# A change to a kernel

A Trainium2 kernel in raw Bass. Each change is traced through the code before it is run; then its result is given, and at the end why.

## The inputs

From the reference program:

~~~python
D_MODEL = 1024
BATCH = 1
SEQ = 1024
DEPTH = 1
CHUNK = 64
HEAD_DIM = 64
A_HEADS = 8
A_KV_HEADS = 2
A_GROUP = A_HEADS // A_KV_HEADS
WINDOW = 128
WINDOW_CHUNKS = WINDOW // CHUNK
BAND = WINDOW_CHUNKS * CHUNK
B_HEADS = 4
B_V_DIM = 2 * HEAD_DIM
Q_BLOCK = 128
A_Q = A_HEADS * HEAD_DIM
A_KV = A_KV_HEADS * HEAD_DIM
B_QK = B_HEADS * 2 * HEAD_DIM
B_V = B_HEADS * B_V_DIM
D_MIX = A_Q + B_V
D_IN = A_Q + 2 * A_KV + 2 * B_QK + B_V
SPLITS = [A_Q, A_Q + A_KV, A_Q + 2 * A_KV, A_Q + 2 * A_KV + B_QK, A_Q + 2 * A_KV + 2 * B_QK]
N_BUCKETS = 32
MAX_DISTANCE = 128
D_FF = 2816
CONV_WIDTH = 3
D_PLE = 256
NEG_INF = -1e30
EPS = 1e-6
kernel_name = 'hybrid_swa_sink_diffattn_convffn_block'
_drawn_inputs = setup_inputs
def setup_inputs(seed: int = 0) -> dict:
    key = jax.random.key(seed)
    ks = jax.random.split(key, 20)
    f32 = jnp.float32
    nrm = lambda k, shp, sc: jax.random.normal(k, shp, f32) * sc
    return {
        'x': nrm(ks[0], (BATCH, SEQ, D_MODEL), 1.0),
        'p': nrm(ks[1], (DEPTH, BATCH, SEQ, D_PLE), 1.0),
        'w_in': nrm(ks[2], (DEPTH, D_MODEL, D_IN), D_MODEL ** -0.5),
        'w_out': nrm(ks[3], (DEPTH, D_MIX, D_MODEL), D_MIX ** -0.5),
        'sinks': nrm(ks[4], (DEPTH, A_HEADS), 0.5),
        'lambda_q': nrm(ks[5], (DEPTH, 2, HEAD_DIM), 0.1),
        'lambda_k': nrm(ks[6], (DEPTH, 2, HEAD_DIM), 0.1),
        'subln_gain': 1.0 + nrm(ks[7], (DEPTH, B_V_DIM), 0.02),
        'rel_bias': nrm(ks[8], (N_BUCKETS, A_HEADS + B_HEADS), 0.5),
        'norm_mix': 1.0 + nrm(ks[9], (DEPTH, D_MODEL), 0.02),
        'norm_ffn': 1.0 + nrm(ks[10], (DEPTH, D_MODEL), 0.02),
        'norm_ple': 1.0 + nrm(ks[11], (DEPTH, D_MODEL), 0.02),
        'w_ffn_in': nrm(ks[12], (DEPTH, D_MODEL, 2 * D_FF), D_MODEL ** -0.5),
        'conv_w': nrm(ks[13], (DEPTH, CONV_WIDTH, D_FF), CONV_WIDTH ** -0.5),
        'conv_b': nrm(ks[14], (DEPTH, D_FF), 0.01),
        'w_ffn_out': nrm(ks[15], (DEPTH, D_FF, D_MODEL), D_FF ** -0.5),
        'w_ple': nrm(ks[16], (DEPTH, D_PLE, D_MODEL), D_PLE ** -0.5),
        'w_ple_gate': nrm(ks[17], (DEPTH, D_MODEL, D_MODEL), D_MODEL ** -0.5),
        'norm_final': 1.0 + nrm(ks[18], (D_MODEL,), 0.02),
    }
def setup_inputs(seed=0):
    import zlib
    import numpy as np
    out = dict(_drawn_inputs(seed))
    spreads = {}
    factors = {'sinks': 64.0,
     'subln_gain': 5.159,
     'norm_mix': 2.819,
     'norm_ffn': 4.352,
     'norm_ple': 64.0,
     'conv_b': 25.338,
     'norm_final': 8.444}
    for name, (base, spread) in spreads.items():
        noise = np.random.default_rng([zlib.crc32(name.encode()), seed]).standard_normal(out[name].shape)
        drawn = base * np.exp(spread * noise) if base else spread * noise
        out[name] = __import__('jax').numpy.asarray(drawn.astype(out[name].dtype))
    for name, factor in factors.items():
        out[name] = (out[name] * factor).astype(out[name].dtype)
    return out
~~~

## The kernel

This version passes the check below. Parts that the changes do not touch are left out, as marked.

~~~python
import math
from contextlib import ExitStack
import numpy as np
import concourse.bass as bass
from concourse import mybir
F32 = mybir.dt.float32
F32R = mybir.dt.float32r
ALU = mybir.AluOpType
ACT = mybir.ActivationFunctionType
AX = mybir.AxisListType
P = 128
D = 1024
SEQ = 1024
KD = D // P
NT = SEQ // P
CHUNK = 64
NCH = SEQ // CHUNK
HD = 64
AH, AKV, BH = 8, 2, 4
NB, MAXD = 32, 128
DFF = 2816
NF = DFF // P
DPLE = 256
KP = DPLE // P
EPS = 1e-6
LAMBDA_INIT = 0.8 - 0.6 * math.exp(-0.3 * 0)
Q_SCALE = HD ** -0.5
QA0, KA0, VA0 = 0, 512, 640
QB0, KB0, VB0 = 768, 1280, 1792
HALF = 512
REL0 = 255
NREL = 384
FAR_BUCKET = NB // 2 - 1
LOWEST = -3.0e38
HIGHEST = 3.0e38
MASKED = 1e30
SPLIT3 = ((0, 0), (0, 1), (1, 0))
def bucket_one_hot():
    rel = np.arange(NREL) - REL0
    nb = NB // 2
    n = np.abs(rel)
    exact = nb // 2
    nf = np.maximum(n, 1).astype(np.float32)
    large = exact + (np.log(nf / np.float32(exact)) / np.float32(math.log(MAXD / exact))
                     * np.float32(nb - exact)).astype(np.int32)
    large = np.minimum(large, nb - 1)
    bucket = np.where(rel > 0, nb, 0) + np.where(n < exact, n, large)
    return (bucket[None, :] == np.arange(NB)[:, None]).astype(np.float32)
def build(nc, x, p, w_in, w_out, sinks, lambda_q, lambda_k, subln_gain, rel_bias, norm_mix, norm_ffn,
# ... lines 50 to 52 left out
    early = ExitStack()
    attn = ExitStack()
    late = ExitStack()
    def sb(stack, name, shape, dt=F32):
        return stack.enter_context(nc.sbuf_tensor(name, shape, dt))
    sems = {}
    def sem(name):
        sems[name] = ctx.enter_context(nc.semaphore(name))
        return sems[name]
    first = ExitStack()
    act_t = sb(first, "act_t", [P, 2, KD, SEQ], F32R)
    first.close()
    act_f = sb(ctx, "act_f", [P, 2 * KD * SEQ])
    ident = sb(ctx, "ident", [P, P])
    cols = sb(ctx, "cols", [P, 4 * NF])
    stat = sb(ctx, "stat", [P, 64])
    ps = ctx.enter_context(nc.psum_tensor("ps", [P, 8, HALF], F32))
    psf = ps[:, :, :].rearrange("p b n -> p (b n)")
    k_a = sb(attn, "k_a", [P, 2, SEQ], F32R)
    v_a = sb(attn, "v_a", [P, 2 * NT, 2, P], F32R)
    w_raw = sb(attn, "w_raw", [P, KD, P])
    wq = sb(attn, "wq", [P, 12 * D], F32R)
    w_sl = wq[:, 0:4 * D].rearrange("p (s l k n) -> p s l k n", s=2, l=2, k=KD)
    qk = wq[:, 4 * D:12 * D].rearrange("p (s u l n) -> p s u l n", s=2, u=2, l=2)
    v_b = sb(attn, "v_b", [P, NT, BH, 2 * P], F32R)
    small = sb(attn, "small", [P, 64])
    sinkt = sb(attn, "sinkt", [P, 8])
    lamt = sb(attn, "lamt", [P, 8])
    farc = sb(attn, "farc", [P, BH])
    x_in = sb(early, "x_in", [P, 2, D])
    xs0 = sb(early, "xs0", [P, 2, D])
    g_mix = sb(early, "g_mix", [P, D])
    wv_raw = sb(early, "wv_raw", [P, 2, KD, P])
    prow = sb(early, "prow", [P, P])
    oneh = sb(early, "oneh", [NB, NREL])
    relb = sb(early, "relb", [NB, AH + BH])
    brow = sb(early, "brow", [AH + BH, NREL])
    lqk = sb(early, "lqk", [P, 4, HD])
    sink_row = sb(early, "sink_row", [P, AH])
    early.close()
    e_t = sb(attn, "e_t", [P, 2, 2, SEQ])
    a_t = sb(attn, "a_t", [P, 2, SEQ], F32R)
    bias_b = sb(attn, "bias_b", [P, BH, 2 * P])
    bias_a = sb(attn, "bias_a", [P, 2, 2, P])
    g_sub = sb(attn, "g_sub", [P, P])
    o_sb = sb(attn, "o_sb", [P, 2, P])
    o_t = sb(attn, "o_t", [P, P])
    mst = sb(attn, "mst", [P, 2, 2, P], F32R)
    attn.close()
    mst_a = a_t[:, :, HALF:2 * HALF]
    y_t = [bias_a[:, 0, 0, :], bias_a[:, 0, 1, :]]
    sq_out = bias_a[:, 1, 0, :]
    wv = wq[:, 2 * D:12 * D].rearrange("p (l k n) -> p l k n", l=2, k=KD)
    V_CUT = 3 * P
    raws = [wv_raw[:, 0], wv_raw[:, 1], w_raw[:, :, :],
            xs0[:, 1, :].rearrange("p (k n) -> p k n", k=KD), wv_raw[:, 0]]
    q_a = wq[:, 4 * D:12 * D].rearrange("p (s l c u q) -> p s l c u q", s=2, l=2, c=NCH, u=2)
    raw = sb(late, "raw", [P, 3, D])
    h = sb(late, "h", [P, NT, D])
    wbuf = sb(late, "wbuf", [P, 16 * D], F32R)
    xs = sb(late, "xs", [P, 2, D])
    g_ffn = sb(late, "g_ffn", [P, D])
    a_buf = sb(late, "a_buf", [P, D + 8])
    conv = sb(late, "conv", [P, D])
    gel = sb(late, "gel", [P, D])
    more = sb(late, "more", [P, 2 * D + HALF], F32R)
    late.close()
    other = ExitStack()
    raw_f = sb(other, "raw_f", [P, 3 * D])
    hx = sb(other, "hx", [P, NT, D], F32R)
    wbuf_f = sb(other, "wbuf_f", [P, 16 * D])
    rest_f = sb(other, "rest_f", [P, 6 * D + 8])
    more_f = sb(other, "more_f", [P, 2 * D + HALF])
    other.close()
    def bits(ap):
        return ap.bitcast(F32)
    def wo(k, part):
        if k < 2:
            return act_t[:, part, 2 + k, :]
        at = {4: (0, 1), 5: (2, 3), 6: (4, 5), 2: (11, 12), 3: (13, 14), 7: (10, 15)}[k][part] * D
        return wbuf[:, at:at + D]
    HALF_X = slice(0, HALF), slice(HALF, SEQ)
    t4x = wbuf[:, 6 * D:10 * D].rearrange("p (j n) -> p j n", j=4)
    RING = 9
    ring_at = [more[:, 0:D], more[:, D:2 * D], wbuf[:, 15 * D:16 * D]] + [
        wbuf[:, i * D:(i + 1) * D] for i in range(6)]
    def op(k):
        return ring_at[k % RING].rearrange("p (l n) -> p l n", l=2)
    def w_tile(f, gate):
        s = 2 * (f % 2) + gate
        return raw[:, s, :] if s < 3 else g_ffn[:, :]
    def w_half(f, gate, half):
        return w_tile(f, gate)[:, HALF_X[half]]
    def w_there(eng, f, gate):
        s = 2 * (f % 2) + gate
        eng.wait_ge(raw_loaded[s] if s < 3 else S.gffn_in, (48, 48, 32, 16)[s] + 16 * (f // 2 + 1))
    def blk_there(eng, q, n):
        eng.wait_ge(wv_loaded[q], (16 if q < 5 else 0) + 16 * n)
    def s_tmp(n, f):
        if f == 0 and n <= 2:
            return gel[:, HALF_X[n - 1]]
        return xs[:, (n - 1) // 2, HALF_X[(n - 1) % 2]]
    def u_buf(f):
        return wbuf_f[:, (10 + f % 2) * D:(11 + f % 2) * D]
    def su_buf(n):
        return wbuf_f[:, 12 * D + HALF * (n - 1):12 * D + HALF * n]
    p1_buf, u2_buf = wbuf_f[:, 14 * D:14 * D + HALF], wbuf_f[:, 14 * D + HALF:15 * D]
    u3_buf = more_f[:, 2 * D:2 * D + HALF]
    t_tmp = {1: conv[:, 0:HALF], 2: conv[:, HALF:D], 3: u3_buf, 4: a_buf[:, HALF + 4:D + 4]}
    bank_of = {1: 0, 2: 1, 6: 2, 7: 3, 5: 4, 4: 5, 3: 6}
    order = [(1, 0), (2, 0), (1, 1), (2, 1)] + [(n, f) for f in range(2) for n in (6, 7, 5, 4, 3)]
    order += [(n, f) for f in range(2, NF) for n in (1, 2, 6, 7, 5, 4, 3)]
    NPROD = len(order)
    nth = {o: i for i, o in enumerate(order)}
    NQ = NF // 2
    NSTEP = 7 * NQ
    NFILL = NPROD + 2 * NSTEP
    def user(k):
        return k if k < NPROD else NPROD + (k - NPROD) // 2
    def fills_after(pos):
        return [k for k in range(RING, NFILL) if user(k - RING) == pos]
    x_blk = [[act_f[:, l * KD * SEQ + k * SEQ + HALF * hf:l * KD * SEQ + k * SEQ + HALF * (hf + 1)]
              for l in range(2) for k in range(4 * kh, 4 * kh + 4)] for kh in range(2) for hf in range(2)]
    rest = x_blk[1][3:] + x_blk[2] + x_blk[3]
    misc = [conv[:, 0:HALF], conv[:, HALF:D], gel[:, 0:HALF], gel[:, HALF:D], a_buf[:, 0:HALF]]
    res = {1: x_blk[0] + x_blk[1][0:3],
           5: rest[0:NQ],
           4: rest[NQ:] + misc[0:1],
           3: [wbuf_f[:, 6 * D + HALF * i:6 * D + HALF * (i + 1)] for i in range(8)] + misc[1:4],
           2: [wbuf_f[:, 10 * D + HALF * i:10 * D + HALF * (i + 1)] for i in range(10)] + misc[4:5]}
    B_RES = (1, 3, 4, 1, 5, 2, 3)
    PROD_OF = (1, 2, 3, 6, 5, 7, 4)
    QUADS = (((0, 0), (0, 1), (1, 0), (1, 1)), ((0, 0),), ((0, 1),), ((0, 1), (1, 0), (1, 1)),
             ((0, 1), (1, 1)), ((1, 1), (1, 0)), ((1, 0),))
    added = np.cumsum([4 * len(x) for x in QUADS]).tolist()
    group_bank = ((0, 1, 2, 7), (3, 4, 5, 6))
    def wg_raw(r):
        return act_f[:, (KD + r) * SEQ:(KD + r + 1) * SEQ]
    def wp_raw(k):
        return wbuf_f[:, (6 + KP + k) * D:(7 + KP + k) * D]
    def banks(r):
        return group_bank[r % 2]
    def u_raw(s):
        return raw[:, s % 4 // 2, HALF_X[s % 2]]
    O_TILE = (0, 4, 1, 5, 2, 6, 3, 7)
    turn_no = {(1, 0): 1, (2, 0): 2, (3, 0): 3, (1, 1): 4, (4, 0): 5, (2, 1): 6, (3, 1): 7, (1, 2): 8, (4, 1): 9,
               (2, 2): 10, (3, 2): 11, (1, 3): 12, (4, 2): 13, (2, 3): 14, (3, 3): 15, (4, 3): 16}
    def turn_bank(g, j):
        return 4 if turn_no[g, j] % 2 else 6
    ut = wbuf[:, 10 * D:14 * D].rearrange("p (s l n) -> p s l n", s=2, l=2)
    pt = wbuf[:, 14 * D:15 * D].rearrange("p (s l n) -> p s l n", s=2, l=2)
    wp = wbuf[:, 6 * D:10 * D].rearrange("p (l k n) -> p l k n", l=2, k=KP)
    g_ple, g_fin = g_ffn, raw[:, 2, :]
    p_in = xs[:, 1, :].rearrange("p (s n) -> p s n", s=2)
    u_ops = nc.dram_tensor("u_ops", (7, NQ, P, HALF), F32).ap()
    h_mem = nc.dram_tensor("h_mem", (NT, P, D), F32).ap()
    names = """a_stored ident_ready cols_in cols_t onehot_in brow_t brow_ready brow_out bias_in consts_in
    consts_ready consts_scaled gain_in sq0 ms0 pow0 xs0_ready tr0 xhi0 xlo0 wv_hi wv_lo vproj vhi vlo vshift
    w_loaded w_hi w_lo unit_done unit_hi unit_lo
    a_scores a_logits a_exp a_probs a_turned a_thi a_tlo a_pv a_ohi a_olo
    b_scores b_max b_exp b_diff b_turned b_thi b_tlo b_pv b_part b_sum b_sq b_y b_yturned b_yhi b_ylo
    wo_hi wo_lo mix_c mix_45 mix_23 c_done c_added oproj h_mid sq1 ms1 pow1 xs1_ready tr1 xhi1 xlo1 gffn_in
    t_tok t3_tok op_hi op_lo prod s1 s2 s3 s4 p1_out u2 u4 tap0 c11 c12 c21 c22 conv_done gelu_done
    u_ready su u_st pad_zero t_low h_fin wp_in wg_hi wg_lo gple_in gfin_in sq2 ms2 pow2 xs2_ready tr2 xhi2 xlo2 gate_done pp_done
    sig_done gated h_new sq3 ms3 pow3 o_ready o_stored dve_self act_self pool_self""".split()
    for n in names:
        sem(n)
    S = type("S", (), sems)
    def ring(name, n):
        return [ctx.enter_context(nc.semaphore(f"{name}{k}")) for k in range(n)]
    x_loaded, wv_loaded, p_loaded = ring("x_loaded", 4), ring("wv_loaded", NF // 2), ring("p_loaded", 2)
    raw_loaded = ring("raw_loaded", 3)
    b_stored = ring("b_stored", 2)
    x_again = ring("x_again", NT)
    tiles = [[(KA0, P)]]
    for s in range(2):
        for u in range(2):
            tiles.append([(QA0 + HD * (2 * s + u), HD), (QA0 + HD * (4 + 2 * s + u), HD)])
    for hh in range(BH):
        tiles.append([(QB0 + P * hh, P)])
        tiles.append([(KB0 + P * hh, P)])
    NTILE = len(tiles)
    NUNIT = 2 * NTILE
    FIRST_UNITS = 7
    w_count = np.cumsum([16 * len(t) for t in tiles]).tolist()
    NA, NBS = 2 * NT, BH * NT
    HALVES = 2 * (NUNIT - FIRST_UNITS)
    def a_fill(n):
        return n if n < NA + 2 else None
    def b_fill(n):
        return NA + 2 + n if n < HALVES - NA - 2 else None
    def turned_with(n):
        if n % NT == 0:
            return ()
        ms = (n - 5, n - 4) if n % NT == 1 else (n - 4,)
        return tuple(m for m in ms if 0 <= m < NBS)
    def y_bank(n, m):
        at = 5 * HALF + P * ((n - 1) % NT + 1 if n <= NBS else 0) + P * (m - turned_with(n)[0])
        return psf[:, at:at + P]
    C_ROWS = 2
    C_FROM = 22
    VIA_DRAM = 2 * NT
    def c_units(n):
        if n < C_FROM:
            return ()
        if n < NBS:
            return (n - C_FROM,)
        first = NBS - C_FROM + 2 * (n - NBS)
        return tuple(c for c in (first, first + 1) if c < 2 * NT)
    def c_bank(c):
        return c % 2 if c > NBS - C_FROM else 0
    O_ROWS = (4, 5, 6, 2, 3, 7)
    WO_ORDER = (0, 1) + O_ROWS
    WO_SPLITS = {20: (0,), 21: (1,), 25: (2,), 26: (3,), NBS: (4,), NBS + 2: (5,), NBS + 3: (6,)}
    def mix_dst(m, part):
        hh, i = m // NT, m % NT
        if m < VIA_DRAM:
            return mst[:, m % 2, part, 0:P]
        return act_t[:, part, 4 + hh, i * P:(i + 1) * P]
    def e_a(n):
        return e_t[:, n % 3 // 2, n % 3 % 2, HALF:2 * HALF]
    def first_key(n, c):
        return HD if n % NT == 0 and c == 0 else 0
    def tile_dst(j, half, part):
        sl = slice(HALF * half, HALF * (half + 1))
        if j == 0:
            return k_a[:, part, sl]
        st, u = (j - 1) // 2, (j - 1) % 2
        if st < 2:
            return q_a[:, st, part, NCH // 2 * half:NCH // 2 * (half + 1), u, :]
        return qk[:, st % 2, u, part, sl]
    def unit_src(u):
        src = ps[:, unit_bank(u), :]
        return src.rearrange("p (c q) -> p c q", q=CHUNK) if 1 <= u // 2 <= 4 else src
    def unit_scale(j):
        if j == 0 or (j > 4 and j % 2 == 0):
            return None
        return Q_SCALE if j <= 4 else -Q_SCALE
    def far_view(w):
        return psf[:, HALF:5 * HALF].rearrange("p (m x) -> p m x", m=2)[:, :, 0:w]
    def unit_bank(u):
        return u % 2 if u < FIRST_UNITS else 0
    w_in_v = w_in.rearrange("(k p) n -> p k n", p=P)
    w_fi = w_ffn_in.rearrange("(k p) n -> p k n", p=P)
    def row(v, n):
        return bass.AP(v.tensor, v.offset, [[0, P], [1, n]])
    block = ctx.enter_context(nc.Block())
    @block.sync
    def _(sp):
        sp.dma_start(x_in[:, 0, :], x[0:P, :]).then_inc(x_loaded[0], 16)
        sp.dma_start(g_mix[:, :], row(norm_mix, D)).then_inc(S.gain_in, 16)
        def load_v(r):
            c = VB0 + P * r if r < 4 else VA0
            if r == 4:
                sp.wait_ge(S.wv_lo, 1)
            sp.dma_start(raws[r], w_in_v[:, :, c:c + P]).then_inc(wv_loaded[r], 16)
        load_v(0)
        load_v(1)
        load_v(2)
        load_v(3)
        sp.dma_start(x_in[:, 1, :], x[P:2 * P, :]).then_inc(x_loaded[1], 16)
        sp.dma_start(prow[0:3 * NF, :], conv_w.rearrange("c (f p) -> (c f) p", p=P)).then_inc(S.cols_in, 16)
        sp.dma_start(prow[3 * NF:4 * NF, :], conv_b.rearrange("(f p) -> f p", p=P)).then_inc(S.cols_in, 16)
        sp.dma_start(oneh[:, :], onehot).then_inc(S.onehot_in, 16)
        sp.dma_start(relb[:, :], rel_bias).then_inc(S.onehot_in, 16)
        for j in range(2):
            sp.dma_start(lqk[:, j], row(lambda_q[j], HD)).then_inc(S.consts_in, 16)
            sp.dma_start(lqk[:, 2 + j], row(lambda_k[j], HD)).then_inc(S.consts_in, 16)
        sp.dma_start(sink_row[:, :], row(sinks, AH)).then_inc(S.consts_in, 16)
        sp.dma_start(farc[:, :], row(rel_bias[FAR_BUCKET, AH:AH + BH], BH)).then_inc(S.consts_in, 16)
        load_v(4)
        def load_w(j):
            if j == 0:
                sp.wait_ge(S.wv_lo, 3)
            else:
                sp.wait_ge(S.w_lo, j)
            at = 0
            for c, n in tiles[j]:
                sp.dma_start(w_raw[:, :, at:at + n], w_in_v[:, :, c:c + n]).then_inc(S.w_loaded, 16)
                at += n
        for t in range(2, NT):
            sp.wait_ge(S.xs0_ready, t - 1)
            sp.dma_start(x_in[:, t % 2, :], x[t * P:(t + 1) * P, :]).then_inc(x_loaded[t % 2], 16)
            if t == 2:
                load_w(0)
        sp.wait_ge(S.brow_ready, 1)
        sp.dma_start(bias_rows, bass.AP(brow[:, :].tensor, brow[:, :].offset,
                                        [list(brow[:, :].ap[0]), [0, P], [1, NREL]])).then_inc(S.brow_out, 16)
        load_w(1)
        load_w(2)
        sp.wait_ge(S.xs0_ready, NT)
        sp.wait_ge(S.tr0, NT)
        sp.wait_ge(S.wv_lo, 5)
        sp.wait_ge(S.consts_ready, 1)
        sp.wait_ge(S.brow_out, 16)
        pitch = P * NREL
        for hb in range(BH):
            sp.dma_start(bias_b[:, hb, :],
                         bass.AP(bias_rows.tensor, (AH + hb) * pitch + REL0 - P, [[NREL - 1, P], [1, 2 * P]])
                         ).then_inc(S.bias_in, 16)
        for s in range(2):
            for g in range(2):
                for hh in range(2):
                    sp.dma_start(bias_a[HD * hh:HD * hh + HD, s, g, :],
                                 bass.AP(bias_rows.tensor, (4 * g + 2 * s + hh) * pitch + REL0 - HD,
                                         [[NREL - 1, HD], [1, P]])).then_inc(S.bias_in, 16)
        sp.dma_start(g_sub[:, :], row(subln_gain, P)).then_inc(S.bias_in, 16)
        sp.wait_ge(S.vlo, NT)
        sp.wait_ge(S.vhi, NT)
        sp.dma_start(bits(v_a[HD:P, NT:2 * NT]), bits(v_a[0:HD, 0:NT])).then_inc(S.vshift, 16)
        sp.dma_start(bits(v_a[0:HD, NT + 1:2 * NT]), bits(v_a[HD:P, 0:NT - 1])).then_inc(S.vshift, 16)
        for j in range(3, 6):
            load_w(j)
        for n in range(NA):
            sp.wait_ge(S.a_olo, n + 1)
            sp.dma_start(mix_a[n], bits(mst_a[0:HD])).then_inc(S.a_stored, 16)
            if n % 4 == 0:
                load_w(6 + n // 4)
            if n == NA - 1:
                load_w(10)
        def mix_a_back(kt, done):
            g, st = kt // 2, kt % 2
            for l in range(2):
                for e in range(2):
                    at = P * (2 * g + e)
                    sp.dma_start(bits(act_t[HD * e:HD * e + HD, l, kt, :]).rearrange("d (t q) -> d t q", q=P),
                                 mix_a[st * NT:(st + 1) * NT, :, l, at:at + P].rearrange("t d q -> d t q")
                                 ).then_inc(done, 16)
        def mix_b_back(hh, done):
            for l in range(2):
                sp.dma_start(bits(act_t[:, l, 4 + hh, :]).rearrange("d (i q) -> d i q", q=P),
                             mix_b[hh * NT:(hh + 1) * NT, :, l, :].rearrange("i d q -> d i q")).then_inc(done, 16)
        def residual(t):
            sp.dma_start(h[:, t, :], x[t * P:(t + 1) * P, :]).then_inc(x_again[t], 16)
        def load_wo(j):
            k = WO_ORDER[j]
            if j >= 3:
                sp.wait_ge(S.wo_lo, j - 2)
            sp.dma_start(raw[:, j % 3, :], w_out[k * P:(k + 1) * P, :]).then_inc(raw_loaded[j % 3], 16)
        for n in range(VIA_DRAM):
            sp.wait_ge(S.b_ylo, n + 1)
            sp.dma_start(mix_b[n], bits(mst[:, n % 2])).then_inc(b_stored[n % 2], 16)
            if n in (0, 4):
                load_w(11 + n // 4)
            if n == 10:
                sp.wait_ge(S.a_pv, NA)
                sp.wait_ge(S.a_stored, 16 * NA)
                for j in range(3):
                    load_wo(j)
        sp.wait_ge(S.unit_done, NUNIT)
        mix_a_back(0, S.mix_c)
        mix_a_back(1, S.mix_c)
        sp.wait_ge(S.w_lo, NTILE)
        residual(0)
        residual(1)
        sp.wait_ge(b_stored[0], 16 * (VIA_DRAM // 2))
        sp.wait_ge(b_stored[1], 16 * (VIA_DRAM // 2))
        mix_b_back(0, S.mix_45)
        mix_b_back(1, S.mix_45)
        for t in range(2, NT):
            residual(t)
        for j in range(3, KD):
            load_wo(j)
            if j == 5:
                sp.wait_ge(S.c_done, 2 * NT)
                mix_a_back(2, S.mix_23)
                mix_a_back(3, S.mix_23)
        sp.dma_start(g_ffn[:, :], row(norm_ffn, D)).then_inc(S.gffn_in, 16)
        def load_a(f):
            if f >= 2:
                sp.wait_ge(S.s4, f - 1)
                sp.wait_ge(S.s3, f - 1)
            sp.dma_start(w_tile(f, 0).rearrange("p (k n) -> p k n", k=KD), w_fi[:, :, f * P:(f + 1) * P]
                         ).then_inc(raw_loaded[2 * (f % 2)], 16)
        def load_g(f):
            if f >= 2:
                sp.wait_ge(S.s1, f - 1)
                sp.wait_ge(S.op_lo, nth[4, f - 2] + 1)
            sp.dma_start(w_tile(f, 1).rearrange("p (k n) -> p k n", k=KD), w_fi[:, :, DFF + f * P:DFF + (f + 1) * P]
                         ).then_inc(S.gffn_in if f % 2 else raw_loaded[1], 16)
        def store_u(f):
            q = f // 2
            sp.wait_ge(S.u_ready, f + 1)
            if f % 2 == 0:
                if q >= 1:
                    sp.wait_ge(S.u_st, 112 * q)
                sp.dma_start(u_ops[0, q], u_buf(f)[:, 0:HALF]).then_inc(S.u_st, 16)
            else:
                sp.wait_ge(S.u_st, 112 * q + 16)
                sp.dma_start(u_ops[1, q], u_buf(f)[:, 0:HALF]).then_inc(S.u_st, 16)
                sp.dma_start(u_ops[6, q], u_buf(f)[:, HALF:SEQ]).then_inc(S.u_st, 16)
                sp.wait_ge(S.su, 4 * q + 1)
                sp.dma_start(u_ops[5, q], su_buf(3)).then_inc(S.u_st, 16)
                sp.wait_ge(S.su, 4 * q + 2)
                sp.dma_start(u_ops[4, q], su_buf(1)).then_inc(S.u_st, 16)
                sp.wait_ge(S.su, 4 * q + 3)
                sp.dma_start(u_ops[3, q], su_buf(2)).then_inc(S.u_st, 16)
                sp.wait_ge(S.su, 4 * q + 4)
                sp.dma_start(u_ops[2, q], su_buf(4)).then_inc(S.u_st, 16)
        sp.wait_ge(S.wo_lo, KD)
        load_a(0)
        load_g(0)
        load_a(1)
        for i in range(NT):
            sp.wait_ge(S.h_mid, i + 1)
            sp.dma_start(h_mem[O_TILE[i]], h[:, O_TILE[i], :]).then_inc(x_again[O_TILE[i]], 16)
        sp.wait_ge(S.xs1_ready, NT)
        load_g(1)
        for f in range(2, NF):
# ... lines 462 to 465 left out
        def load_u(s):
            r, q = s // NQ, s % NQ
            if s >= 4:
                sp.wait_ge(S.op_lo, NPROD + 2 * (s - 4) + 1)
            sp.wait_ge(S.u_st, 112 * q + (16 if r == 0 else 112))
            sp.dma_start(u_raw(s), u_ops[r, q]).then_inc(x_loaded[s % 4], 16)
        def load_b(n, q):
            if n >= 3:
                blk_there(sp, q, n - 2)
            f = 2 * q + (n >= 3)
            half = n % 2 if n <= 2 else n - 3
            sp.dma_start(res[n][q], w_ffn_out[f * P:(f + 1) * P, HALF * (1 - half if n <= 2 else half):
                                              HALF * (2 - half if n <= 2 else half + 1)]).then_inc(wv_loaded[q], 16)
        def load_h(t):
            sp.dma_start(h[:, t, :], h_mem[t]).then_inc(x_again[t], 16)
# ... lines 481 to 552 left out
    def _(pool):
# ... lines 554 to 558 left out
        def power(src, dst, ready, done, n):
            pool.wait_ge(ready, n + 1)
            nc.gpsimd.tensor_tensor(dst, src, stat[:, 63:64], ALU.pow).then_inc(done, 1)
# ... lines 562 to 564 left out
        def link(ins):
            chain[0] += 1
            ins.then_inc(S.pool_self, 1)
            pool.wait_ge(S.pool_self, chain[0])
        for n in range(NBS):
            o, st = o_t[:, :], 16 + 3 * (n % 2)
            pool.wait_ge(S.b_part, n + 1)
# ... lines 572 to 583 left out
        def minus(dst, a, b, done):
            nc.gpsimd.tensor_tensor(dst, a, b, ALU.subtract).then_inc(done, 1)
        def plus(dst, a, b, done):
            nc.gpsimd.tensor_tensor(dst, a, b, ALU.add).then_inc(done, 1)
        def s1(f):
            w_there(pool, f, 1)
            if f == 0:
                pool.wait_ge(S.oproj, 1)
            if f == 1:
                pool.wait_ge(S.tr1, turn_no[2, 3])
                pool.wait_ge(S.t_tok, 4)
            if f >= 2:
                pool.wait_ge(S.op_lo, nth[5, f - 1] + 1)
            plus(s_tmp(1, f), w_half(f, 1, 0), w_half(f, 1, 1), S.s1)
        def s3(f):
            w_there(pool, f, 0)
            if f == 0:
                pool.wait_ge(S.tr1, turn_no[2, 3])
                pool.wait_ge(S.t_tok, 4)
                pool.wait_ge(S.t3_tok, 4)
            else:
                pool.wait_ge(S.op_lo, nth[7, f - 1] + 1)
            minus(s_tmp(3, f), w_half(f, 0, 0), w_half(f, 1, 0), S.s3)
# ... lines 607 to 667 left out
    def _(act):
        def copy(dst, src, done, scale=1.0):
            nc.scalar.activation(dst, src, ACT.Copy, scale=scale).then_inc(done, 1)
        def square(src, junk, acc, done):
            nc.scalar.activation(junk, src, ACT.Square, accum_out=acc).then_inc(done, 1)
        def split_v(r):
            act.wait_ge(wv_loaded[r], 16)
            copy(wv[:, 0, :, P * r:P * r + P], raws[r], S.wv_hi)
        def split_w(j):
            act.wait_ge(S.w_loaded, w_count[j])
            if j == 1:
                act.wait_ge(S.vproj, NT)
            if j >= 2:
                act.wait_ge(S.unit_done, 2 * (j - 1))
            copy(w_sl[:, j % 2, 0], w_raw[:, :, :], S.w_hi)
# ... lines 683 to 713 left out
        def unit_hi(u):
            j, half = u // 2, u % 2
            act.wait_ge(S.unit_done, u + 1)
            copy(tile_dst(j, half, 0), unit_src(u), S.unit_hi, unit_scale(j) or 1.0)
# ... lines 718 to 725 left out
        def after_unit(u):
            if u % 2 == 1 and next_w[0] < NTILE:
                split_w(next_w[0])
                next_w[0] += 1
        def b_exps(n):
            pr, w = n % 2, P * (n % NT + 1)
            o = 32 + 16 * pr
            if n >= 2:
                act.wait_ge(S.b_diff, n - 1)
                act.wait_ge(S.b_turned, n - 1)
            for m in range(2):
                at = HALF * (1 + 2 * m)
                act.wait_ge(S.b_max, 2 * n + m + 1)
                nc.scalar.activation(e_t[:, pr, m, 0:w], psf[:, at:at + w], ACT.Exp, scale=-1.0,
                                     bias=small[:, o + 2 + m:o + 3 + m],
                                     accum_out=small[:, o + 8 + m:o + 9 + m]).then_inc(S.b_exp, 1)
        def wo_hi(x):
            act.wait_ge(raw_loaded[x % 3], 16 * (x // 3 + 1))
            if x == 0:
                act.wait_ge(S.unit_done, NUNIT)
            if x == 2:
                act.wait_ge(S.b_scores, 2 * (NBS - NT))
            if x == 4:
                act.wait_ge(S.b_scores, 2 * NBS)
            if x == 5:
                act.wait_ge(S.b_pv, NBS)
            copy(wo(WO_ORDER[x], 0), raw[:, x % 3, :], S.wo_hi)
        def fill_hi(part):
            if part is not None and part % 2 == 1:
                unit_hi(FIRST_UNITS + part // 2)
                after_unit(FIRST_UNITS + part // 2)
# ... lines 757 to 779 left out
        def pending_w(n):
            part = b_fill(n - 1) if n >= 1 else None
            if part is not None and part % 2 == 1:
                after_unit(FIRST_UNITS + part // 2)
        for n in range(NBS + 5):
            if 2 <= n <= NBS + 1:
                act.wait_ge(S.b_turned, n - 1)
            for m in turned_with(n - 1):
# ... lines 788 to 792 left out
                copy(mix_dst(m, 0), y_bank(n - 1, m), S.b_yhi)
            if 2 <= n <= NBS + 1:
                m = n - 2
                w = P * (m % NT + 1)
# ... lines 797 to 801 left out
                copy(a_t[:, 0, 0:w], psf[:, 5 * HALF:5 * HALF + w], S.b_thi)
            if 3 <= n <= NBS + 2:
                m = n - 3
                act.wait_ge(S.b_pv, m + 1)
# ... lines 806 to 811 left out
            pending_w(n)
            if 2 <= n < NBS:
                b_exps(n)
            part = b_fill(n)
            if part is not None and part % 2 == 1:
                unit_hi(FIRST_UNITS + part // 2)
            if 3 <= n <= NBS + 2:
                m = n - 3
                act.wait_ge(S.b_sum, m + 1)
# ... lines 821 to 898 left out
        def pos(n, f):
            act.wait_ge(S.prod, nth[n, f] + 1)
        def fill(n, f):
            for k in fills_after(nth[n, f]):
                op_hi(k)
        def p1_out(f):
            pos(1, f)
            if f >= 1:
                act.wait_ge(S.u2, f)
                act.wait_ge(S.c11, f)
            copy(p1_buf, ps[:, bank_of[1], :], S.p1_out)
        def tap0(f):
            act.wait_ge(S.c12, f + 1)
            nc.scalar.activation(conv[:, :], a_buf[:, 0:SEQ], ACT.Identity, scale=cols[:, f:f + 1],
                                 bias=cols[:, f + 3 * NF:f + 3 * NF + 1]).then_inc(S.tap0, 1)
        def gelu(f):
            act.wait_ge(S.conv_done, f + 1)
            if f >= 1:
                act.wait_ge(S.u_ready, f)
            nc.scalar.activation(gel[:, :], conv[:, :], ACT.Gelu).then_inc(S.gelu_done, 1)
# ... lines 919 to 956 left out
        def wg_split(r):
            if r == 0:
                act.wait_ge(S.t_low, 4 * NQ)
            blk_there(act, r, 5)
            copy(act_t[:, 0, r, :], wg_raw(r), S.wg_hi)
        def wp_split(k):
            act.wait_ge(S.wp_in, 16 * KP)
            act.wait_ge(S.prod, NPROD + NSTEP)
            copy(wp[:, 0, k, :], wp_raw(k), S.wg_hi)
        def ple_norm(t):
            act.wait_ge(S.h_fin, added[3] + t + 1 if t < 4 else added[5] + t - 3)
            if t >= 1:
                act.wait_ge(S.tr2, t)
            square(h[:, t, :], xs[:, 0, :], stat[:, 56 + t % 2:57 + t % 2], S.sq2)
        def ple_hi(t):
            act.wait_ge(S.tr2, t + 1)
            if t >= 2:
                act.wait_ge(S.pp_done, t - 1)
            b = 3 if t < 2 else 0
            nc.scalar.activation(ut[:, t % 2, 0, :], ps[:, b:b + 2, :].rearrange("p b n -> p (b n)"), ACT.Copy)
            copy(pt[:, t % 2, 0, :], ps[:, 5 if t < 2 else 2, 0:DPLE], S.xhi2)
# ... lines 978 to 1010 left out
    def _(dve):
        self_n = [0]
        def link(ins):
            self_n[0] += 1
            ins.then_inc(S.dve_self, 1)
            dve.wait_ge(S.dve_self, self_n[0])
        def low(dst, src, hi, done, scale=None):
            if scale is None:
                ins = nc.vector.tensor_tensor(dst, src, hi.bitcast(F32), ALU.subtract)
            else:
                ins = nc.vector.scalar_tensor_tensor(out=dst, in0=src, scalar=scale, in1=hi.bitcast(F32),
                                                     op0=ALU.mult, op1=ALU.subtract)
            if done is not None:
                ins.then_inc(done, 1)
            return ins
        def mean_eps(src, dst, width, done):
            nc.vector.tensor_scalar(dst, src, 1.0 / width, EPS, ALU.mult, ALU.add).then_inc(done, 1)
        def split_v(r):
            dve.wait_ge(S.wv_hi, r + 1)
            dst = wv[:, :, :, P * r:P * r + P]
            low(dst[:, 1], raws[r], dst[:, 0], S.wv_lo)
        def split_w(j):
            dve.wait_ge(S.w_hi, j + 1)
            low(w_sl[:, j % 2, 1], w_raw[:, :, :], w_sl[:, j % 2, 0], S.w_lo)
# ... lines 1035 to 1079 left out
        def unit_lo(u):
            j, half = u // 2, u % 2
            dve.wait_ge(S.unit_hi, u + 1)
            low(tile_dst(j, half, 1), unit_src(u), tile_dst(j, half, 0), S.unit_lo,
                unit_scale(j))
# ... lines 1085 to 1090 left out
        def after_unit(u):
            if u % 2 == 1 and next_w[0] < NTILE:
                split_w(next_w[0])
                next_w[0] += 1
# ... lines 1095 to 1135 left out
        def wo_low(x):
            dve.wait_ge(S.wo_hi, x + 1)
            low(wo(WO_ORDER[x], 1), raw[:, x % 3, :], wo(WO_ORDER[x], 0), S.wo_lo)
        def c_add(c):
            sl = slice(HALF * (c % 2), HALF * (c % 2 + 1))
            dve.wait_ge(x_again[c // 2], 16)
            dve.wait_ge(S.c_done, c + 1)
            nc.vector.tensor_tensor(h[:, c // 2, sl], ps[:, c_bank(c), :], h[:, c // 2, sl], ALU.add).then_inc(S.c_added, 1)
        def fill_lo(part):
            if part is not None and part % 2 == 1:
                unit_lo(FIRST_UNITS + part // 2)
                after_unit(FIRST_UNITS + part // 2)
# ... lines 1148 to 1194 left out
        def pending_w(n):
            part = b_fill(n - 1) if n >= 1 else None
            if part is not None and part % 2 == 1:
                after_unit(FIRST_UNITS + part // 2)
        for n in range(NBS + 5):
            if 2 <= n <= NBS:
                b_diffs(n - 1)
            if 2 <= n <= NBS + 1:
                m = n - 2
                w = P * (m % NT + 1)
                dve.wait_ge(S.b_thi, m + 1)
                low(a_t[:, 1, 0:w], psf[:, 5 * HALF:5 * HALF + w], a_t[:, 0, 0:w], S.b_tlo)
            for m in turned_with(n - 1):
                dve.wait_ge(S.b_yhi, turned_with(n - 1)[-1] + 1)
                low(mix_dst(m, 1), y_bank(n - 1, m), mix_dst(m, 0), S.b_ylo)
            if 2 <= n < NBS:
                b_logits(n)
            pending_w(n)
# ... lines 1213 to 1219 left out
        def minus(dst, a, b):
            return nc.vector.tensor_tensor(dst, a, b, ALU.subtract)
        def s2(f):
            dve.wait_ge(S.s1, f + 1)
            w_there(dve, f, 0)
            minus(s_tmp(2, f), s_tmp(1, f), w_half(f, 0, 0)).then_inc(S.s2, 1)
        def s4(f):
            if f == 0:
                dve.wait_ge(S.tr1, turn_no[2, 3])
                dve.wait_ge(S.t3_tok, 4)
            dve.wait_ge(S.s2, f + 1)
            minus(s_tmp(4, f), w_half(f, 0, 1), s_tmp(2, f)).then_inc(S.s4, 1)
# ... lines 1232 to 1247 left out
        def x_lo(g, j):
            dve.wait_ge(S.xhi1, turn_no[g, j])
            b = turn_bank(g, j)
            src = ps[:, b:b + 2, :]
            if g <= 2:
                sl = slice((j + 4 * (g - 1)) * P, (j + 4 * (g - 1) + 1) * P)
                low(act_t[:, 1, :, sl], src.rearrange("p b (k n) -> p (b k) n", k=4), act_t[:, 0, :, sl], S.xlo1)
            elif g == 3:
                dst = hx[:, :, :].rearrange("p (u j) n -> p u j n", u=2)[:, :, j, :]
                low(dst[:, :, HALF:D], src, dst[:, :, 0:HALF], S.xlo1)
            else:
                low(t4x[:, j, HALF:D], ps[:, b, :], t4x[:, j, 0:HALF], S.xlo1)
# ... lines 1260 to 1290 left out
        def pos(n, f):
            dve.wait_ge(S.prod, nth[n, f] + 1)
        def fill(n, f):
            for k in fills_after(nth[n, f]):
                op_lo(k)
        def c11(f):
            pos(2, f)
            dve.wait_ge(S.p1_out, f + 1)
            if f >= 1:
                dve.wait_ge(S.conv_done, f)
            nc.vector.tensor_tensor(a_buf[:, 2:2 + HALF], ps[:, bank_of[2], :], p1_buf, ALU.add).then_inc(S.c11, 1)
        def u2(f):
            pos(6, f)
            dve.wait_ge(S.p1_out, f + 1)
            nc.vector.tensor_tensor(u2_buf, ps[:, bank_of[6], :], p1_buf, ALU.add).then_inc(S.u2, 1)
        def u3(f):
            pos(7, f)
            dve.wait_ge(S.u2, f + 1)
            if f >= 1:
                dve.wait_ge(S.c21, f)
            link(nc.vector.tensor_tensor(u3_buf, ps[:, bank_of[7], :], u2_buf, ALU.add))
        def u4_c22(f):
            q = f // 2
            pos(5, f)
            nc.vector.tensor_tensor(u2_buf, ps[:, bank_of[5], :], u2_buf, ALU.add).then_inc(S.u4, 1)
            if q >= 1:
                dve.wait_ge(S.su, 4 * q - 2)
                if f % 2 == 1:
                    dve.wait_ge(S.u_st, 112 * q)
            nc.vector.tensor_tensor(u_buf(f)[:, HALF:SEQ], ps[:, bank_of[5], :], u3_buf, ALU.add).then_inc(S.c22, 1)
        def c21(f):
            q = f // 2
            pos(4, f)
            if q >= 1:
                if f % 2 == 0:
                    dve.wait_ge(S.su, 4 * q - 1)
                else:
                    dve.wait_ge(S.su, 4 * q)
                dve.wait_ge(S.u_st, 112 * q)
            nc.vector.tensor_tensor(u_buf(f)[:, 0:HALF], ps[:, bank_of[4], :], u3_buf, ALU.add).then_inc(S.c21, 1)
        def c12(f):
            pos(3, f)
            dve.wait_ge(S.u4, f + 1)
            if f >= 1:
                dve.wait_ge(S.conv_done, f)
            nc.vector.tensor_tensor(a_buf[:, 2 + HALF:2 + SEQ], ps[:, bank_of[3], :], u2_buf, ALU.add).then_inc(S.c12, 1)
        def taps(f):
            def tap(n):
                return cols[:, f + NF * n:f + NF * n + 1]
            dve.wait_ge(S.tap0, f + 1)
            link(nc.vector.scalar_tensor_tensor(out=conv[:, :], in0=a_buf[:, 1:1 + SEQ], scalar=tap(1), in1=conv[:, :],
                                                op0=ALU.mult, op1=ALU.add))
            nc.vector.scalar_tensor_tensor(out=conv[:, :], in0=a_buf[:, 2:2 + SEQ], scalar=tap(2), in1=conv[:, :],
                                           op0=ALU.mult, op1=ALU.add).then_inc(S.conv_done, 1)
        def gated(f):
            dve.wait_ge(S.gelu_done, f + 1)
            dve.wait_ge(S.c21, f + 1)
            nc.vector.tensor_tensor(u_buf(f), u_buf(f), gel[:, :], ALU.mult).then_inc(S.u_ready, 1)
# ... lines 1349 to 1400 left out
        def h_adds(r, i0, i1):
            for i in range(i0, min(i1, 4 * len(QUADS[r]))):
                m, n = QUADS[r][i // 4]
                t = 4 * m + i % 4
                dve.wait_ge(S.prod, NPROD + NQ * (r + 1))
                if r == 0:
                    dve.wait_ge(x_again[t], 48)
                nc.vector.tensor_tensor(h[:, t, HALF_X[n]], ps[:, banks(r)[i % 4], :], h[:, t, HALF_X[n]], ALU.add
                                        ).then_inc(S.h_fin, 1)
        def ple_norm(t):
            dve.wait_ge(S.sq2, t + 1)
            mean_eps(stat[:, 56 + t % 2:57 + t % 2], stat[:, 20 + t:21 + t], D, S.ms2)
            dve.wait_ge(S.pow2, t + 1)
            if t == 0:
                dve.wait_ge(S.gple_in, 16)
            nc.vector.scalar_tensor_tensor(out=xs[:, 0, :], in0=h[:, t, :], scalar=stat[:, 28 + t:29 + t],
                                           in1=g_ple[:, :], op0=ALU.mult, op1=ALU.mult).then_inc(S.xs2_ready, 1)
        def ple_lo(t):
            dve.wait_ge(S.xhi2, t + 1)
            b = 3 if t < 2 else 0
            low(ut[:, t % 2, 1, :], ps[:, b:b + 2, :].rearrange("p b n -> p (b n)"), ut[:, t % 2, 0, :], None)
            low(pt[:, t % 2, 1, :], ps[:, 5 if t < 2 else 2, 0:DPLE], pt[:, t % 2, 0, :], S.xlo2)
# ... lines 1423 to 1474 left out
    def _(pe):
        def mm(dst, lhs, rhs, start, stop):
            return nc.tensor.matmul(dst, lhs, rhs, start=start, stop=stop)
# ... lines 1478 to 1482 left out
        def turn8(src, bank, done):
            for k in range(KD):
                ins = nc.tensor.transpose(psf[:, bank * HALF + k * P:bank * HALF + (k + 1) * P],
                                          src[:, k * P:(k + 1) * P], ident[:, :])
            ins.then_inc(done, 1)
# ... lines 1488 to 1527 left out
        def c_unit(c):
            t, half = c // 2, c % 2
            if c == 0:
                pe.wait_ge(S.wo_lo, C_ROWS)
                pe.wait_ge(S.mix_c, 16 * 4 * C_ROWS)
                pe.wait_ge(S.unit_lo, NUNIT)
            elif c == NBS - C_FROM + 1:
                pe.wait_ge(S.b_exp, 2 * NBS)
            else:
                pe.wait_ge(S.c_added, c - 1 if c_bank(c - 1) != c_bank(c) else c)
# ... lines 1538 to 1542 left out
        def a_out(m, g, c):
            return ps[0:HD, 6 + m % 2, 2 * P * g:2 * P * (g + 1)].rearrange("d (e c q) -> d e c q", e=2, c=2)[:, :, c, :]
# ... lines 1545 to 1567 left out
        for n in range(NA + 3):
# ... lines 1569 to 1613 left out
            if a_fill(n) is not None:
                unit(FIRST_UNITS + a_fill(n) // 2, a_fill(n) % 2)
        for n in range(NBS + 4):
            if 2 <= n < NBS:
                b_score(n)
            if b_fill(n) is not None:
                unit(FIRST_UNITS + b_fill(n) // 2, b_fill(n) % 2)
            for c in c_units(n):
                c_unit(c)
            if 2 <= n <= NBS + 1:
                pe.wait_ge(S.b_tlo, n - 1)
            for y in turned_with(n - 1):
                pe.wait_ge(S.b_ylo, y + 1)
            for y in turned_with(n):
                pe.wait_ge(S.b_y, y + 1)
                nc.tensor.transpose(y_bank(n, y), y_t[y % 2], ident[:, :]).then_inc(S.b_yturned, 1)
            if 1 <= n <= NBS:
                m = n - 1
                nk = m % NT + 1
# ... lines 1633 to 1636 left out
                ins.then_inc(S.b_turned, 1)
            if 2 <= n <= NBS + 1:
                m = n - 2
                hb, nk = m // NT, m % NT + 1
# ... lines 1641 to 1649 left out
        pe.wait_ge(S.c_added, 2 * NT)
        pe.wait_ge(S.b_ylo, NBS)
        pe.wait_ge(S.mix_45, 16 * 4)
        def oproj(i, rows):
# ... lines 1654 to 1666 left out
        def turn4(src, bank):
            for k in range(4):
                ins = nc.tensor.transpose(ps[:, bank, k * P:(k + 1) * P], src[:, k * P:(k + 1) * P], ident[:, :])
            return ins
# ... lines 1671 to 1717 left out
        def product(n, f, x):
            i = nth[n, f]
            pe.wait_ge(S.op_lo, i + 1)
            dst = ps[:, bank_of[n], :]
            if n in (4, 6, 7):
                dst = dst.rearrange("p (j n) -> p j n", j=4)
            for k in range(4):
                for z, (a, b) in enumerate(SPLIT3):
                    ins = mm(dst, op(i)[:, a, k * P:(k + 1) * P], x[b][k], k == 0 and z == 0,
                             k == 3 and z == 2)
            ins.then_inc(S.prod, 1)
        def p1(f):
            if f >= 1:
                pe.wait_ge(S.p1_out, f)
            product(1, f, x_b11)
        def p2(f):
            if f >= 1:
                pe.wait_ge(S.c11, f)
            product(2, f, x_b21)
        def p6(f):
            if f >= 1:
                pe.wait_ge(S.u2, f)
            product(6, f, x_t2)
        def p7(f):
            if f >= 1:
                pe.wait_ge(S.u4, f)
            product(7, f, x_t3)
        def p5(f):
            if f >= 1:
                pe.wait_ge(S.c22, f)
            product(5, f, x_t1)
        def p4(f):
            if f >= 1:
                pe.wait_ge(S.c21, f)
            product(4, f, x_t4)
        def p3(f):
            if f >= 1:
                pe.wait_ge(S.c12, f)
            product(3, f, x_b22)
# ... lines 1757 to 1802 left out
        def ple_turn(t):
            pe.wait_ge(S.xs2_ready, t + 1)
            pe.wait_ge(p_loaded[t % 2], 16 * (t // 2 + 1))
            if t >= 1:
                pe.wait_ge(S.xlo2, t)
            for k in range(KP):
                nc.tensor.transpose(ps[:, 5 if t < 2 else 2, k * P:(k + 1) * P], p_in[:, t % 2, k * P:(k + 1) * P],
                                    ident[:, :])
            turn8(xs[:, 0, :], 3 if t < 2 else 0, S.tr2)
# ... lines 1812 to 1850 left out
_INS = ['x', 'p', 'w_in', 'w_out', 'sinks', 'lambda_q', 'lambda_k', 'subln_gain', 'rel_bias', 'norm_mix',
        'norm_ffn', 'norm_ple', 'w_ffn_in', 'conv_w', 'conv_b', 'w_ffn_out', 'w_ple', 'w_ple_gate', 'norm_final']
def kernel(**inputs):
# ... lines 1854 to 1857 left out
    for name in _INS:
# ... lines 1859 to 1864 left out
        args.append(nc.dram_tensor(f"in_{name}", a.shape, F32, kind="ExternalInput").ap())
    oh = bucket_one_hot()
    arrays["in_onehot"] = oh
    args.append(nc.dram_tensor("in_onehot", oh.shape, F32, kind="ExternalInput").ap())
    args.append(nc.dram_tensor("out_0", (SEQ, D), F32, kind="ExternalOutput").ap())
    args.append(nc.dram_tensor("bias_rows", (AH + BH, P, NREL), F32).ap())
    args.append(nc.dram_tensor("mix_a", (2 * NT, HD, 2, HALF), F32).ap())
    args.append(nc.dram_tensor("mix_b", (BH * NT, P, 2, P), F32).ap())
# ... lines 1873 to 1876 left out
~~~

## The check

Each version is built for the chip and then run in the instruction-level simulator with its race detector on. The run must end, and the outputs must be finite and agree with the reference within bounds. A version can fail by a data race, a semaphore race, a deadlock, NaN or inf, wrong values, a read of memory that it has not written, or a refusal by the build. The simulator fills memory that was never written with NaN and refuses most reads of bytes that still belong to an earlier tile.

## Change 1, to the kernel above

~~~diff
--- before.py
+++ after.py
@@ -250,15 +250,15 @@
         at = 5 * HALF + P * ((n - 1) % NT + 1 if n <= NBS else 0) + P * (m - turned_with(n)[0])
         return psf[:, at:at + P]
     C_ROWS = 2
-    C_FROM = 22
+    C_FROM = NBS
     VIA_DRAM = 2 * NT
     def c_units(n):
         if n < C_FROM:
             return ()
         if n < NBS:
             return (n - C_FROM,)
-        first = NBS - C_FROM + 2 * (n - NBS)
-        return tuple(c for c in (first, first + 1) if c < 2 * NT)
+        first = NBS - C_FROM + 5 * (n - NBS)
+        return tuple(c for c in range(first, first + 5) if c < 2 * NT)
     def c_bank(c):
         return c % 2 if c > NBS - C_FROM else 0
     O_ROWS = (4, 5, 6, 2, 3, 7)
~~~

### Trace

1. Hunk by hunk. `C_FROM` goes from 22 to NBS = 32, which moves the first c unit to trip 32 and changes the constant NBS - C_FROM from 10 to 0. `c_units(n)` for n >= 32 now gives five units from 5*(n-32), instead of two from 10 + 2*(n-32). `c_bank` is textually unchanged but now reads `c % 2 if c > 0 else 0`. Touched: PSUM banks 0 and 1, `c_done`, `c_added`, and the places of `c_unit` and `c_add` in the loops.

2. Coverage. n=31 gives (); n=32 gives 0..4; n=33 gives 5..9; n=34 gives 10..14; n=35 gives 15; n=36 is empty. The PE loop is `range(NBS + 4)`, trips 0..35, so all 16 units are issued. The `c_added` wait for 16 after the loop stays reachable.

3. Banks and waits in `c_unit`. c=0 uses bank 0 and takes the first branch: `wo_lo` 2, `mix_c` 128, `unit_lo` 26. `mix_a_back(0)` and `(1)` make 8 DMAs, which is 128. c=1 matches `NBS - C_FROM + 1` = 1 and waits for `b_exp` 64. c=2 is in bank 0, the previous unit in bank 1, so it waits for `c_added` 1, the add of unit 0. c=3 waits for 2, whose last add is unit 1 in bank 1. c=15 waits for 14, the add of unit 13. Each bank is reused only after its own add.

4. Is bank 1 free at c=1? Scores use banks 1 to 4, and `b_exps` reads `psf[:, at:at + w]` after `b_max`. `b_exp` 64 therefore covers the last Exp and the maxima before it. Turned tiles start at 5*HALF and reach bank 6; at n=32 `y_bank` would lie at 5*HALF + 1024, bank 7. No overlap with banks 0 and 1.

5. Is bank 0 free of projection units? HALVES = 38 and NA + 2 = 18, so `b_fill` ends at n=19; `unit_lo` 26 at c=0 closes the reads.

6. Does the later run spoil operands? Units use two rows, mix rows 0 and 1 of `act_t` with `wo(0)`, `wo(1)` in rows 2 and 3. Rows 2 and 3 are overwritten by `mix_a_back(2)` and `(3)`, behind `sp.wait_ge(S.c_done, 2 * NT)`. `mix_dst` for m >= 16 writes rows 6 and 7; `mix_b_back` writes rows 4 and 5. The operands survive.

7. Can the later c_done 16 close a cycle through SP? `load_wo(6)` comes after that wait, and `WO_SPLITS` places x=6 at trip 35, where ACT waits for its load. Unit 15 is now at PE trip 35 but ahead of that trip's `b_ylo` wait. Reaching trip 35 needs `b_ylo` 30 and `b_y` 31 at trip 34, neither of which needs wo split 6. Split 5 at trip 34 waits for `b_pv` 32, issued in PE trip 33. The SP chain is open.

8. Can five units in one trip deadlock against DVE? At PE trip 32, c=2 needs the add of unit 0 from the same trip; previously a trip needed only adds of earlier trips. Before its tail, DVE trip 32 needs `b_thi` 31, from `b_turned` 31 in PE trip 31, and `b_diffs(31)`, whose body is left out, on Exps of trip 31. None needs PE work behind the c units of trip 32. If the tail runs `c_add` over the same n, adds 0, 1, 2 feed units 2, 3, 4.

9. Trip 33: DVE needs `b_thi` 32, from `b_turned` 32 at the end of PE trip 32, which is reached once unit 4 has issued. Trip 34 needs `b_yhi` for (28, 29), turned in PE trip 33. Trip 35 needs only adds up to 13. The same-trip placement runs through.

10. The call of `c_add` is itself in the missing DVE tail. Were it one trip late, DVE trip 33 would need `b_turned` 32, behind unit 2, and the engines would stop. The old pairs fit either placement, so the printed lines do not settle it.

11. `c_add` also waits for `x_again` 16. Residual loads depend on `w_lo`, `unit_done` and `b_stored` of the first 16 rows, all before trip 32, so h is loaded. Between consecutive adds on DVE the written h slices are disjoint.

12. Weighing: banks, operands and the SP chain close. The riskiest new access is unit 2 overwriting bank 0 within the same trip, closed by the `c_added` wait of step 3. The remaining risk is a hang from an add placed one trip late, which no printed line shows. The forecast is a pass with that reservation.

Verdict before the run: it passes the check (chance of passing: 75 in 100).

### Result

The version passed the check. It also gave the right result on a Trainium2 chip.

## Why change 1 passed

A near version failed with a data race:

~~~text
PsumBankConflict: PSUM bank conflict (core 0): DVE READ(ps) and the earlier PE WRITE(ps) both use PSUM bank 0, partitions 0-31, and nothing orders them: the earlier instruction is PE instruction #2250 and engine DVE is only synchronized with PE instructions through #2244.
Prior Instruction I-9611 :  PE Matmult out=[dt.float32@ps_set:[[4096, 128], [1, 512]]] in=[dt.float32r@act_t_set+3072:[[16384, 128], [1, 512]], dt.float32r@act_t_set+9344:[[16384, 128], [1, 128]]] start_tensor_calc=False stop_tensor_calc=True tile_size=(128, 128) tile_position=(0, 0)  update:S[c_done]++1
[cut]
~~~

From that version to this one:

~~~diff
--- before.py
+++ after.py
@@ -251,5 +251,5 @@
         return psf[:, at:at + P]
     C_ROWS = 2
-    C_FROM = NBS - 1
+    C_FROM = NBS
     VIA_DRAM = 2 * NT
     def c_units(n):
~~~

It could most easily have broken on one bank, in the branch `elif c == NBS - C_FROM + 1:`. That unit waits only for `b_exp`, so it must be the first unit in its bank. `c_bank` puts every unit up to `NBS - C_FROM` in bank 0 and goes by parity after that. With `C_FROM = NBS` the branch falls on c = 1, which is in bank 1, and unit 2 returns to bank 0 behind `c_added` 1. With the old 22 it fell on c = 11, also bank 1.

With `C_FROM = NBS - 1` it fell on c = 2. Units 1 and 2 then both used bank 0, and unit 2 never waited for the add of unit 1. In the message the PE write reads `act_t_set+9344` = 8192 + 1024 + 128 (part 1, row 1, token tile 1) and `act_t_set+3072` (row 3, first half): that is unit 2. It ends in `c_done`. DVE is synchronized through #2244, six matmuls before #2250, likely the end of unit 1, so the reader is likely `c_add(1)`.

The deciding rule, that two engines on one PSUM bank and quadrant must be ordered, is in the Trainium skill's PSUM page and in the message. The parity condition comes from the code.

The trace in hindsight. The forecast was right. Step 3 decided it: it placed c = 1 in bank 1 and found the `c_added` 1 wait before unit 2 returns to bank 0. Step 4 closed the `b_exp` side of bank 1. 

Steps 8 and 10 rested on left-out lines, the place of the `c_add` calls and `b_diffs`. The pass settles step 10: the adds that units 2 to 4 wait for do not sit one trip late, behind `b_turned` 32, or the engines would have stopped. The trace did not say that the branch at `NBS - C_FROM + 1` is safe only when that number is odd.

To carry over. When a constant that sets both a bank choice and a special-case wait is moved, evaluate both at the boundary unit and the one before it, and check that a unit skipping the release wait does not reuse its predecessor's PSUM bank.
